# A change to a kernel

A Trainium2 kernel in raw Bass. Each change is traced through the code before it is run; then its result is given, and at the end why.

## The inputs

From the reference program:

~~~python
D_MODEL = 1024
BATCH = 1
SEQ = 256
DEPTH = 2
CONV_DIM = D_MODEL // 2
CONV_WIDTH = 31
POOL_WINDOWS = (2, 4, 8, 16)
N_POOL_GROUPS = len(POOL_WINDOWS)
POOL_DIM = D_MODEL // 2
POOL_GROUP_DIM = POOL_DIM // N_POOL_GROUPS
POOL_GROUP_OUT = D_MODEL // N_POOL_GROUPS
IN_SPLITS = (CONV_DIM, 2 * CONV_DIM, 2 * CONV_DIM + POOL_DIM, 2 * CONV_DIM + POOL_DIM + D_MODEL)
IN_COLS = 2 * CONV_DIM + POOL_DIM + 2 * D_MODEL
D_FF = 2816
N_EXPERTS = 8
TOP_K = 2
D_FF_EXPERT = 3584
RMS_EPS = 1e-6
LN_EPS = 1e-5
kernel_name = "hybrid_conv_pool_gated_moe_trunk"
_drawn_inputs = setup_inputs
def setup_inputs(seed: int = 0) -> dict:
    key = jax.random.key(seed)
    ks = iter(jax.random.split(key, 32))
    n_dense = (DEPTH + 1) // 2
    n_moe = DEPTH // 2
    f32 = jnp.float32
    def nrm(shape, scale):
        return jax.random.normal(next(ks), shape, f32) * scale
    def gain(shape):
        return 1.0 + 0.02 * jax.random.normal(next(ks), shape, f32)
    return {
        "x": nrm((BATCH, SEQ, D_MODEL), 1.0),
        "mix_norm": gain((DEPTH, D_MODEL)),
        "w_in": nrm((DEPTH, D_MODEL, IN_COLS), D_MODEL ** -0.5),
        "conv_dw": nrm((DEPTH, CONV_WIDTH, CONV_DIM), CONV_WIDTH ** -0.5),
        "conv_dw_b": nrm((DEPTH, CONV_DIM), 0.02),
        "conv_ln_g": gain((DEPTH, CONV_DIM)),
        "conv_ln_b": nrm((DEPTH, CONV_DIM), 0.02),
        "w_conv_out": nrm((DEPTH, CONV_DIM, D_MODEL), CONV_DIM ** -0.5),
        "w_pool": nrm((DEPTH, N_POOL_GROUPS, POOL_GROUP_DIM, POOL_GROUP_OUT), POOL_GROUP_DIM ** -0.5),
        "pool_scale": gain((DEPTH, D_MODEL)),
        "w_out": nrm((DEPTH, D_MODEL, D_MODEL), D_MODEL ** -0.5),
        "ffn_norm": gain((DEPTH, D_MODEL)),
        "dense_w_gate": nrm((n_dense, D_MODEL, D_FF), D_MODEL ** -0.5),
        "dense_w_up": nrm((n_dense, D_MODEL, D_FF), D_MODEL ** -0.5),
        "dense_w_down": nrm((n_dense, D_FF, D_MODEL), D_FF ** -0.5),
        "router_w": nrm((n_moe, D_MODEL, N_EXPERTS), D_MODEL ** -0.5),
        "moe_w_gate": nrm((n_moe, N_EXPERTS, D_MODEL, D_FF_EXPERT), D_MODEL ** -0.5),
        "moe_w_up": nrm((n_moe, N_EXPERTS, D_MODEL, D_FF_EXPERT), D_MODEL ** -0.5),
        "moe_w_down": nrm((n_moe, N_EXPERTS, D_FF_EXPERT, D_MODEL), D_FF_EXPERT ** -0.5),
        "final_norm": gain((D_MODEL,)),
    }
def setup_inputs(seed=0):
    import zlib
    import numpy as np
    out = dict(_drawn_inputs(seed))
    spreads = {}
    factors = {}
    for name, (base, spread) in spreads.items():
        noise = np.random.default_rng([zlib.crc32(name.encode()), seed]).standard_normal(out[name].shape)
        drawn = base * np.exp(spread * noise) if base else spread * noise
        out[name] = __import__('jax').numpy.asarray(drawn.astype(out[name].dtype))
    for name, factor in factors.items():
        out[name] = (out[name] * factor).astype(out[name].dtype)
    return out
~~~

## The kernel

This version passes the check below. Parts that the changes do not touch are left out, as marked.

~~~python
from contextlib import ExitStack
import numpy as np
import concourse.bass as bass
from concourse import mybir
ALU = mybir.AluOpType
ACT = mybir.ActivationFunctionType
AX_X = mybir.AxisListType.X
F32 = mybir.dt.float32
F32R = mybir.dt.float32r
I32 = mybir.dt.int32
P = 128
UNIT = 2048
# ... lines 13 to 15 left out
OVER = 3
# ... lines 17 to 20 left out
        self.per_item, self.n, self.item = per_item, {}, None
    def at(self, sem, n):
        per = self.per_item.get(sem.name, 0)
        return n if self.item is None or not per else self.item * per + n
    def next(self, sem, step=1):
        self.n[sem.name] = self.n.get(sem.name, 0) + step
        return self.at(sem, self.n[sem.name])
def trunk_kernel(nc, x, mix_norm, w_in, conv_dw, conv_dw_b, conv_ln_g, conv_ln_b, w_conv_out, w_pool, pool_scale,
                 w_out, ffn_norm, dense_w_gate, dense_w_up, dense_w_down, router_w, moe_w_gate, moe_w_up,
                 moe_w_down, final_norm, out):
    _, S, D = x.shape
    L = w_in.shape[0]
    TAPS, CD = conv_dw.shape[1:]
    GROUPS, GD, GO = w_pool.shape[1:]
    FD = dense_w_gate.shape[2]
    E, _, FE = moe_w_gate.shape[1:]
    TB = S // P
    KD = D // P
    CC = CD // P
    N = 512
    PAD = TAPS - 1
    WINDOWS = (2, 4, 8, 16)
    REACH = max(WINDOWS)
# ... lines 44 to 64 left out
    FC = FE // N
    DC = FD // N
# ... lines 67 to 86 left out
    def dense_units():
# ... lines 88 to 95 left out
        last = 4 * (DC - 1)
        return units + half + [column_unit(d, last, c) for c in (0, N)] + row_units(d, 4 * DC, 2)
    MIXER = 2 * 7 + 1 + 2 + 4
    STREAM = mixer_units(0) + dense_units() + mixer_units(1)
    U0 = len(STREAM)
    UI = FC * 6
    assert U0 == 2 * MIXER + 33 and U0 % SPLIT == 0 and UI % SPLIT == 0 and UI % RAW == 0
    def item_units(e):
# ... lines 104 to 106 left out
        for c in range(FC):
            units += slab_units(g, c * N) + slab_units(u, c * N)
            if c:
                units += row_units(d, (c - 1) * 4, 4)
# ... lines 111 to 118 stand in the diff
    ring_order = [(U0 + j) % RAW for j in range(RAW)] + list(range(RAW, PLACES))
    seldom = [place for turn, place in enumerate(ring_order) if turn not in (0, 4)]
    rest = [j for j in range(UI) if j not in OFTEN]
    assert len(rest) % len(seldom) == 0
# ... lines 123 to 139 left out
    for slot in range(PLACES):
        PER_ITEM[f"raw_landed{slot}"] = 16 * item_place.count(slot)
    def where(n, in_loop):
# ... lines 143 to 148 stand in the diff
        def sem(name):
            return ctx.enter_context(nc.semaphore(name))
        vecs = sb("vecs", [P, 56])
        small = sb("small", [P, 16])
        items = sb("items", [P, 8], I32)
# ... lines 154 to 157 left out
        xs = sb("xs", [P, TB, D])
        work = sb("work", [P, TB, D])
        hT_hi = sb("hT_hi", [P, KD, S], F32R)
        hT_lo = sb("hT_lo", [P, KD, S], F32R)
        tokA = sb("tokA", [P, TB, N])
        tokP = sb("tokP", [P, TB, N])
# ... lines 164 to 168 left out
        onehot, spreadT = sb("onehot", [P, TB, P], F32R), sb("spreadT", [P, TB, P], F32R)
        y_hi, y_lo = sb("y_hi", [P, D], F32R), sb("y_lo", [P, D], F32R)
# ... lines 171 to 185 left out
        def carve(*shape):
            n = int(np.prod(shape))
            flat = tap_prod[:, :, :].rearrange("p a b -> p (a b)")[:, carved[0]:carved[0] + n]
            carved[0] += n
            names = "abc"[:len(shape)]
            return flat.rearrange(f"p ({' '.join(names)}) -> p {' '.join(names)}", **dict(zip(names, shape)))
        ones = carve(P)
# ... lines 193 to 198 stand in the diff
        expert = carve(E)
        earlier = carve(E, E)
        over = carve(2, E)
        over_sum = carve(E, E)
        over_sel = carve(OVER, E)
        over_idx = carve(OVER, E)
        over_part = carve(OVER, TB, E)
# ... lines 206 to 218 stand in the diff
        act_lo = cT_lo[:, :].rearrange("p (b f t) -> p b f t", b=TB, f=4)
        late_hi = dT_hi[:, :].rearrange("p (b f t) -> p b f t", b=TB, f=4)
        late_lo = dT_lo[:, :].rearrange("p (b f t) -> p b f t", b=TB, f=4)
# ... lines 222 to 225 left out
        bank = [ctx.enter_context(nc.psum_tensor(f"bank{i}", [P, N], F32)) for i in range(8)]
        piece_landed = [sem(f"piece_landed{i}") for i in range(FIRST * PIECES)]
        raw_landed = [sem(f"raw_landed{i}") for i in range(PLACES)]
        hi_ready, lo_ready, unit_used = sem("hi_ready"), sem("lo_ready"), sem("unit_used")
        x_landed = [sem(f"x_landed{h}") for h in range(2)]
        vecs_landed, taps_landed, rw_landed = sem("vecs_landed"), sem("taps_landed"), sem("rw_landed")
        gain_landed, consts_ready, pool_step = sem("gain_landed"), sem("consts_ready"), sem("pool_step")
# ... lines 233 to 241 stand in the diff
        gates_ready, gate_p_scaled = sem("gates_ready"), sem("gate_p_scaled")
        uT_done, uT_ready, conv_step = sem("uT_done"), sem("uT_ready"), sem("conv_step")
        prod_ready, prod_added = sem("prod_ready"), sem("prod_added")
        pooled_done, dT_hi_ready, dT_ready = sem("pooled_done"), sem("dT_hi_ready"), sem("dT_ready")
        mean_done, centred, centred_sq, var_done = sem("mean_done"), sem("centred"), sem("centred_sq"), sem("var_done")
        std_ready, normed, silu_conv = sem("std_ready"), sem("normed"), sem("silu_conv")
        cT_ready = sem("cT_ready")
        yp_merged, yc_gated, merged_ready = sem("yp_merged"), sem("yc_gated"), sem("merged_ready")
        silu_ready, act_ready = sem("silu_ready"), sem("act_ready")
        actT_landed, actT_hi, actT_ready = sem("actT_landed"), sem("actT_hi"), sem("actT_ready")
        y_hi_ready, y_ready = sem("y_hi_ready"), sem("y_ready")
# ... lines 253 to 260 stand in the diff
        class MixerBanks:
            def __init__(self, low, high, x0, x1):
                self.low, self.high, self.x = low, high, x0 + x1
# ... lines 264 to 279 left out
        DENSE = DenseBanks(*MIX0.following())
# ... lines 281 to 293 left out
        def _(sp):
# ... lines 295 to 334 left out
            sp.wait_ge(tables_ready, 1)
            n_items = sp.value_load(items[0:1, 0:1], min_val=E, max_val=E + OVER)
            with sp.If(n_items > E):
                with sp.Fori(E, n_items) as i:
                    seen.item = i
# ... lines 340 to 349 stand in the diff
            steps = [0]
            def step(ins):
                steps[0] += 1
                ins.then_inc(pool_step, 1)
                pool.wait_ge(pool_step, steps[0])
            step(pool.memset(ident[:, :], 0.0))
            step(pool.affine_select(out=ident[:, :], in_=ident[:, :], compare_op=ALU.not_equal, fill=1.0, base=0,
                                    pattern=[[-1, P]], channel_multiplier=1))
# ... lines 358 to 361 left out
            pool.memset(small[:, 12:13], 0.0).then_inc(consts_ready, 1)
# ... lines 363 to 365 left out
            for g, w in enumerate(WINDOWS):
# ... lines 367 to 370 left out
                for band, cols in ((band_0, P + REACH), (band_1, P)):
                    step(pool.affine_select(out=band[:, g, :], in_=band[:, g, :], compare_op=ALU.is_ge, fill=0.0, base=0,
                                            pattern=[[1, cols]], channel_multiplier=-1))
                    step(pool.affine_select(out=band[:, g, :], in_=band[:, g, :], compare_op=ALU.is_ge, fill=0.0,
                                            base=w - 1, pattern=[[-1, cols]], channel_multiplier=1))
                    step(pool.tensor_tensor(band[:, g, 0:P], band[:, g, 0:P], ident[:, :], ALU.subtract))
            pool.memset(small[:, 12:13], 0.0).then_inc(consts_ready, 1)
            inverse_root()
            def router_constants():
                step(pool.memset(ones[:, :], 1.0))
                step(pool.affine_select(out=before[:, :], in_=ones[:, :], compare_op=ALU.is_gt, fill=0.0, base=0,
                                        pattern=[[1, P]], channel_multiplier=-1))
                step(pool.iota(slot_int[:, :], pattern=[[1, P]], base=0, channel_multiplier=0))
                step(pool.tensor_copy(slot_no[:, :], slot_int[:, :]))
                for e in range(E):
                    pool.memset(rev[:, :, e:e + 1], float(E - e))
                    pool.memset(expert[:, e:e + 1], float(e))
# ... lines 388 to 393 stand in the diff
            for l in range(L):
                for c, first, n, before_this in ADDS:
# ... lines 396 to 399 left out
                    pool.tensor_tensor(conv[:, c, :], part, tap_prod[:, (len(PRODUCTS) * l + n) % PRODS, :],
                                       ALU.add).then_inc(prod_added, 1)
                pool.wait_ge(gain_landed, seen.next(gain_landed, 16))
                pool.wait_ge(gates_ready, seen.next(gates_ready, 2 * TB))
                for h in range(2):
                    for b in range(TB):
                        pool.wait_ge(gates_ready, seen.next(gates_ready))
                        part = gate_p[:, b, h * N:(h + 1) * N]
                        pool.tensor_tensor(part, part, row_gain[:, h * N:(h + 1) * N], ALU.mult).then_inc(gate_p_scaled, 1)
                if l == L - 1:
# ... lines 410 to 438 stand in the diff
            unit = [0]
            def split_to(n):
                while unit[0] < n:
                    u = unit[0]
                    slot, landed, _ = where(u, seen.item is not None)
                    act.wait_ge(raw_landed[slot], seen.at(raw_landed[slot], landed))
                    if u >= SPLIT:
                        act.wait_ge(unit_used, seen.at(unit_used, u - SPLIT + 1))
                    width = unit_width(u)
                    act.activation(w_hi[:, u % SPLIT, 0:width], place[slot][:, 0:width], ACT.Copy).then_inc(hi_ready, 1)
                    unit[0] += 1
            def rstd(b):
                return small[:, 6 + b:7 + b]
# ... lines 452 to 454 left out
            def operand_block(k, dst, gain, block_of):
                scale = 1.0 if gain is None else vecs[:, gain + k:gain + k + 1]
# ... lines 457 to 464 left out
            def tap_products(l, n):
                while prods[0] < len(PRODUCTS) * l + n:
                    c, j = PRODUCTS[prods[0] - len(PRODUCTS) * l]
                    if prods[0] >= PRODS:
                        old_l, old = divmod(prods[0] - PRODS, len(PRODUCTS))
                        act.wait_ge(prod_added, len(ADDS) * old_l + PRODUCT_USED[old])
                    tap = taps[:, l, CC * j + c:CC * j + c + 1]
                    bias = vecs[:, V_CB + CC * l + c:V_CB + CC * l + c + 1] if j == 0 else 0.0
                    act.activation(tap_prod[:, prods[0] % PRODS, :], uT[:, c, j:j + S], ACT.Identity, scale=tap,
                                   bias=bias).then_inc(prod_ready, 1)
                    prods[0] += 1
# ... lines 476 to 509 left out
            def mixer(l, U, M):
# ... lines 511 to 514 left out
                def sigmoid_of_b(i, banks):
                    act.wait_ge(unit_used, seen.at(unit_used, U + 2 + 2 * i))
                    for b in range(TB):
                        act.activation(tokA[:, b, i * S:(i + 1) * S], bank[banks[b]][:, S:2 * S], ACT.Sigmoid,
                                       scale=rstd(b)).then_inc(sig_ready, 1)
                def u_columns(i):
                    act.wait_ge(uT_done, seen.next(uT_done))
                    act.activation(uT[:, 2 * i:2 * i + 2, PAD:], bank[M.u[i]][:, :].rearrange("p (c t) -> p c t", c=2),
                                   ACT.Copy).then_inc(uT_ready, 1)
# ... lines 524 to 528 left out
                tap_products(l, 7)
                if l == 0:
# ... lines 531 to 558 stand in the diff
                tap_products(l, 46)
                split_to(U + 15)
# ... lines 561 to 565 left out
                for i in range(2):
                    act.wait_ge(pooled_done, seen.next(pooled_done))
                    act.activation(dT_hi[:, 2 * i * S:2 * (i + 1) * S], bank[M.pooled[i]][:, :], ACT.Copy).then_inc(dT_hi_ready, 1)
                act.wait_ge(var_done, seen.next(var_done))
                act.activation(ln_std[:, :], bank[M.var][:, 0:S], ACT.Sqrt, bias=small[:, 13:14]).then_inc(std_ready, 1)
# ... lines 571 to 616 left out
            for k in (0, 1, 4, 5):
                if k % 2 == 0:
                    act.wait_ge(xT_done, seen.next(xT_done, 1 if k == 0 else 2))
                g = V_FFN + KD + k
                act.activation(hT[:, k, :], bank[R_X[k // 2]][:, (k % 2) * S:(k % 2 + 1) * S], ACT.Copy,
                               scale=vecs[:, g:g + 1]).then_inc(routerT_act, 1)
            act.wait_ge(x_ready, seen.next(x_ready, 2 * TB))
            for b in range(TB):
                sum_of_squares(b)
            act.wait_ge(logitsT_done, 1)
# ... lines 627 to 637 stand in the diff
                        act.wait_ge(tokT_landed, seen.next(tokT_landed))
# ... lines 639 to 652 stand in the diff
            act.wait_ge(diff_ready, seen.next(diff_ready))
# ... lines 654 to 675 stand in the diff
                    act.activation(tokA[:, 0, :], bank[0][:, :], ACT.Silu).then_inc(silu_ready, 1)
                split_to(U0 + UI - 1)
# ... lines 678 to 686 stand in the diff
        def _(dve):
            seen = Seen(PER_ITEM)
            unit = [0]
            steps = [0]
            def step(ins):
                steps[0] += 1
                ins.then_inc(dve_step, 1)
                dve.wait_ge(dve_step, steps[0])
            def split_to(n):
                while unit[0] < n:
                    u = unit[0]
                    dve.wait_ge(hi_ready, seen.at(hi_ready, pieces(u + 1)))
# ... lines 699 to 703 left out
            def rstd(b):
                return small[:, 6 + b:7 + b]
# ... lines 706 to 708 left out
            def operand_block(k, hi, lo, gain, block_of):
                scale = 1.0 if gain is None else vecs[:, gain + k:gain + k + 1]
# ... lines 711 to 901 left out
            def router_operand(k):
                if k % 2 == 0:
                    dve.wait_ge(xT_done, 2 * L * KD // 2 + k // 2 + 1)
                g = V_FFN + KD + k
                dve.tensor_scalar(hT[:, k, :], bank[R_X[k // 2]][:, (k % 2) * S:(k % 2 + 1) * S], vecs[:, g:g + 1], None,
                                  ALU.mult).then_inc(routerT_dve, 1)
            router_operand(2)
            router_operand(3)
            add_to_x(1, MIX1.out, all_of(U0))
            router_operand(6)
# ... lines 912 to 918 stand in the diff
            LG = bank[1][:, 0:TB * E].rearrange("p (b e) -> p b e", b=TB)
            dve.wait_ge(logits_done, seen.next(logits_done))
            def best(values, v, sel):
                step(dve.tensor_reduce(pair[:, v, :], values, AX_X, ALU.max))
                for b in range(TB):
                    ins = dve.scalar_tensor_tensor(route[:, CAND, b, :], values[:, b, :], pair[:, v, b:b + 1], rev[:, b, :],
                                                   ALU.is_equal, ALU.mult)
                step(ins)
                step(dve.tensor_reduce(pair[:, 2, :], r(CAND), AX_X, ALU.max))
                step(dve.tensor_tensor(r(sel), rev[:, :, :], per_e(pair[:, 2, :]), ALU.is_equal))
            best(LG, 0, SEL1)
# ... lines 930 to 941 stand in the diff
            slots, combs = table(slot_of, 1, E), table(comb_of, 1, E)
            dve.wait_ge(rank_done, seen.next(rank_done))
            dve.wait_ge(mask_ready, 1)
            step(dve.scalar_tensor_tensor(r(POS), bank[3][:, 0:TB * E].rearrange("p (b e) -> p b e", b=TB), -NOWHERE,
                                          r(MASK), ALU.add, ALU.mult))
            step(dve.tensor_scalar(slots, r(POS), NOWHERE, None, ALU.add))
            def gather_matrix(column):
# ... lines 949 to 956 stand in the diff
            step(dve.tensor_tensor(over_sum[:, :, :], earlier[:, :, :], over[:, 0, :].unsqueeze(1).to_broadcast([P, E, E]), ALU.mult))
            step(dve.tensor_reduce(over[:, 1, :], over_sum[:, :, :], AX_X, ALU.add))
            step(dve.tensor_reduce(over_val[:, N_OVER, 0:1], over[:, 0, :], AX_X, ALU.add))
            dve.tensor_scalar(items[:, 0:1], over_val[:, N_OVER, 0:1], float(E), None, ALU.add)
            for k in range(OVER):
                ins = dve.scalar_tensor_tensor(over_sel[:, k, :], over[:, 1, :], float(k), over[:, 0, :], ALU.is_equal, ALU.mult)
# ... lines 963 to 968 left out
            def overflow_sums(values):
                for k in range(OVER):
                    ins = dve.tensor_tensor(over_part[:, k, :, :], values, over_sel[:, k, :].unsqueeze(1).to_broadcast([P, TB, E]), ALU.mult)
# ... lines 972 to 983 left out
            def gathered_lo():
                for k in range(KD):
# ... lines 986 to 988 left out
                    dve.scalar_tensor_tensor(tokT_lo[:, k, :], bank[6 + k // 4][:, (k % 4) * P:(k % 4 + 1) * P],
                                             vecs[:, g:g + 1], tokT_hi[:, k, :].bitcast(F32), ALU.mult,
                                             ALU.subtract).then_inc(tokT_ready, 1)
            def rest_of_result():
                for h in range(2):
                    part = slice(h * N, (h + 1) * N)
                    dve.wait_ge(y_hi_ready, seen.next(y_hi_ready))
                    dve.tensor_tensor(y_lo[:, part], bank[4 + h][:, :], y_hi[:, part].bitcast(F32), ALU.subtract).then_inc(y_ready, 1)
            def add_scattered(b, column, banks):
                for h in range(2):
                    dve.wait_ge(scatter_done, seen.next(scatter_done))
                    part = xs[:, b, h * N:(h + 1) * N]
                    dve.scalar_tensor_tensor(part, bank[banks[h]][:, :], comb_of[:, bass.ds(column * TB + b, 1)], part,
                                             ALU.mult, ALU.add).then_inc(scatter_added, 1)
            def item_hidden_lo(slot=0):
                dve.wait_ge(actT_hi, seen.next(actT_hi))
# ... lines 1005 to 1040 stand in the diff
            dve.wait_ge(gain_landed, 16 * (L + 1))
            for b in range(TB):
                dve.wait_ge(sumsq_ready, seen.next(sumsq_ready))
                dve.tensor_scalar(small[:, 2 + b:3 + b], small[:, b:b + 1], 1.0 / D, RMS_EPS, ALU.mult, ALU.add).then_inc(meansq_ready, 1)
            for b in range(TB):
                dve.wait_ge(rstd_ready, seen.next(rstd_ready))
                dve.scalar_tensor_tensor(xs[:, b, :], xs[:, b, :], rstd(b), row_gain[:, :], ALU.mult,
                                         ALU.mult).then_inc(result_ready, 1)
        @block.tensor
        def _(pe):
# ... lines 1051 to 1055 left out
            def slab(U, a_hi, a_lo, banks, fresh=None, amid=None, between=None):
                for j in range(2):
# ... lines 1058 to 1060 left out
                    for b, dst in enumerate(banks):
                        for kk in range(4):
# ... lines 1063 to 1067 left out
                            last = product(dst, a_hi[:, k, b * P:(b + 1) * P], a_lo[:, k, b * P:(b + 1) * P],
# ... lines 1069 to 1075 left out
            def rows(U, units, a_hi, a_lo, dst, start, stop, between=None):
                for j in range(units):
                    pe.wait_ge(lo_ready, seen.at(lo_ready, pieces(U + j + 1)))
                    s = (U + j) % SPLIT
                    for b in range(len(dst)):
                        for kk in range(2):
                            for h in range(2):
                                w = slice(kk * D + h * N, kk * D + (h + 1) * N)
                                last = product(bank[dst[b][h]][:, :], a_hi(2 * j + kk, b), a_lo(2 * j + kk, b),
# ... lines 1085 to 1224 left out
            def last_rows(h):
                s = (U + 32) % SPLIT
                for b in range(TB):
                    for kk in range(2):
                        w = slice(kk * D + h * N, kk * D + (h + 1) * N)
                        last = product(bank[DENSE.out[h][b]][:, :], late_hi[:, b, kk, :], late_lo[:, b, kk, :],
# ... lines 1231 to 1243 left out
            for k in range(KD):
# ... lines 1245 to 1250 left out
                last = nc.tensor.matmul(bank[0][0:E, 0:S], rw[:, k, :], hT[:, k, :], start=k == 0, stop=k == KD - 1)
            last.then_inc(logitsT_done, 1)
            pe.wait_ge(logT_ready, 1)
            for b in range(TB):
                last = nc.tensor.transpose(bank[1][:, b * E:(b + 1) * E], logT[:, b * P:(b + 1) * P], ident[0:E, 0:E])
            last.then_inc(logits_done, 1)
            pe.wait_ge(consts_ready, 3)
            pe.wait_ge(mask_ready, seen.next(mask_ready))
            MASK = 4
            mask = route[:, MASK, :, :]
            nc.tensor.matmul(bank[3][:, 0:TB * E], before[:, :], mask.rearrange("p b e -> p (b e)"), start=True, stop=False)
# ... lines 1262 to 1278 stand in the diff
                    last.then_inc(tokT_landed, 1)
            def spread_transposes():
# ... lines 1281 to 1297 stand in the diff
                for c in range(FC):
                    g = U0 + max(0, 6 * c - 2)
                    if c:
                        pe.wait_ge(silu_ready, seen.at(silu_ready, dense_silu + c))
# ... lines 1302 to 1326 stand in the diff
        "w_out", "ffn_norm", "dense_w_gate", "dense_w_up", "dense_w_down", "router_w", "moe_w_gate", "moe_w_up",
        "moe_w_down", "final_norm"]
_OUTS = [((1, 256, 1024), "float32")]
# ... lines 1330 to 1346 left out
~~~

## The check

Each version is built for the chip and then run in the instruction-level simulator with its race detector on. The run must end, and the outputs must be finite and agree with the reference within bounds. A version can fail by a data race, a semaphore race, a deadlock, NaN or inf, wrong values, a read of memory that it has not written, or a refusal by the build. The simulator fills memory that was never written with NaN and refuses most reads of bytes that still belong to an earlier tile.

## Change 1, to the kernel above

~~~diff
--- before.py
+++ after.py
@@ -111,8 +111,8 @@
         return units + row_units(d, (FC - 1) * 4, 4)
     unit_width = lambda n: UNIT if n >= U0 else STREAM[n][0] * STREAM[n][1]
     PER_ITEM = dict(hi_ready=UI, lo_ready=UI, unit_used=UI, silu_ready=FC, act_ready=FC,
-                    actT_landed=FC, actT_hi=FC, actT_ready=FC, y_hi_ready=2, y_ready=2, onehot_ready=1,
-                    spreadT_landed=1, spreadT_ready=1, scatter_done=4, scatter_added=4, gather_done=2, rows_ready=2,
+                    actT_landed=FC, actT_hi=FC, actT_ready=FC, onehot_ready=1, index_done=1, index_ready=1,
+                    current_ready=1, y_scaled=2, gate_passed=2, scattered=16, rows_landed=16,
                     tokT_landed=2, tokT_hi_ready=KD, tokT_ready=KD)
     PLACES = RAW + 3
     OFTEN = {p: turn for turn, first in ((0, 0), (4, 4)) for p in (first, first + 9, first + 17, first + 25, first + 34)}
@@ -143,6 +143,8 @@
         if not in_loop:
             return place_of[n], landed_at[n], unit_before[n]
         return place_of[n], landed_at[n], unit_before[n + UI] - UI
+    xn_rows = nc.dram_tensor("xn_rows", [S, D], F32).ap()
+    sums = nc.dram_tensor("sums", [S + P, D], F32).ap()
     with ExitStack() as ctx:
         def sb(name, shape, dt=F32):
             return ctx.enter_context(nc.sbuf_tensor(name, shape, dt))
@@ -193,6 +195,7 @@
         before = carve(P)
         slot_no = carve(P)
         slot_int = carve(P).bitcast(I32)
+        row_no = carve(TB)
         logT = carve(S)[0:E, :]
         route = carve(8, TB, E)
         rev = carve(TB, E)
@@ -206,13 +209,18 @@
         over_val = carve(4, OVER)
         over_col = carve(OVER, TB)
         pair = carve(8, TB)
+        token = sb("token", [P, TB, 4], F32R)
+        found = sb("found", [P, 4])
+        next_rows, current_row = sb("next_rows", [P, 2], I32), sb("current_row", [P, 1], I32)
         slot_of = sb("slot_of", [P, TABLE * TB])
         comb_of = sb("comb_of", [P, TABLE * TB])
         vec_rows = work[:, 0, 0:P]
         tap_rows = work[:, 0, P:3 * P].rearrange("p (l c) -> p l c", l=L)
         sq = work[:, 1, :]
+        SLOT_ROW, MINUS_SLOT_ROW, NEXT_SHARE, SHARE = (small[:, i:i + 1] for i in range(8, 12))
+        xn = [t[:, :, :].rearrange("p b n -> p (b n)") for t in (tokA, tokP)]
         junk, tok_rows = gate_c[:, 0, :], gate_p[:, 0, :]
-        xn_hi, xn_lo = (t[:, :, :].rearrange("p (b k) s -> p b (k s)", b=TB) for t in (hT_hi, hT_lo))
+        y_rows = junk
         hT = work[:, :, :].rearrange("p b (k s) -> p (b k) s", s=S)
         ln_std, ln_rstd = sq[:, 0:S], sq[:, S:2 * S]
         act_hi = cT_hi[:, :].rearrange("p (b f t) -> p b f t", b=TB, f=4)
@@ -233,9 +241,10 @@
         vecT_done, vecs_ready = sem("vecT_done"), sem("vecs_ready")
         tapsT_done, taps_ready = sem("tapsT_done"), sem("taps_ready")
         result_ready, out_stored = sem("result_ready"), sem("out_stored")
+        gate_passed = sem("gate_passed")
         sumsq_ready, meansq_ready, rstd_ready = sem("sumsq_ready"), sem("meansq_ready"), sem("rstd_ready")
         first_xT_done = sem("first_xT_done")
-        xn_ready, xT_done, hT_hi_ready, hT_ready = sem("xn_ready"), sem("xT_done"), sem("hT_hi_ready"), sem("hT_ready")
+        xT_done, hT_hi_ready, hT_ready = sem("xT_done"), sem("hT_hi_ready"), sem("hT_ready")
         x_ready, dve_step = sem("x_ready"), sem("dve_step")
         left_done = sem("left_done")
         sig_ready, u_ready, p_ready = sem("sig_ready"), sem("u_ready"), sem("p_ready")
@@ -253,8 +262,10 @@
         routerT_act, routerT_dve, logitsT_done, logT_ready = sem("routerT_act"), sem("routerT_dve"), sem("logitsT_done"), sem("logT_ready")
         logits_done, diff_ready, probs_ready = sem("logits_done"), sem("diff_ready"), sem("probs_ready")
         mask_ready, rank_done, total_done, tables_ready = sem("mask_ready"), sem("rank_done"), sem("total_done"), sem("tables_ready")
-        xn_hi_ready = sem("xn_hi_ready")
-        onehot_ready, gather_done, rows_ready = sem("onehot_ready"), sem("gather_done"), sem("rows_ready")
+        xn_ready, xn_stored, x_stored = sem("xn_ready"), sem("xn_stored"), sem("x_stored")
+        onehot_ready, index_done, index_ready = sem("onehot_ready"), sem("index_done"), sem("index_ready")
+        found_ready, current_ready, y_scaled = sem("found_ready"), sem("current_ready"), sem("y_scaled")
+        scattered, rows_landed, sums_landed = sem("scattered"), sem("rows_landed"), sem("sums_landed")
         tokT_landed, tokT_hi_ready, tokT_ready = sem("tokT_landed"), sem("tokT_hi_ready"), sem("tokT_ready")
         spreadT_landed, spreadT_ready = sem("spreadT_landed"), sem("spreadT_ready")
         scatter_done, scatter_added = sem("scatter_done"), sem("scatter_added")
@@ -340,10 +351,32 @@
                     e = sp.value_load(items[0:1, bass.ds(i - (E - 1), 1)], min_val=0, max_val=E - 1)
                     for j, unit in enumerate(item_units(e)):
                         load(U0 + j, unit)
+            sp.wait_ge(scattered, n_items * 16)
+            for b in range(TB):
+                sp.dma_start(xs[:, b, :], sums[b * P:(b + 1) * P, :]).then_inc(sums_landed, 16)
             for b in range(TB):
                 sp.wait_ge(result_ready, b + 1)
                 sp.dma_start(out[0, b * P:(b + 1) * P, :], xs[:, b, :]).then_inc(out_stored, 16)
             sp.wait_ge(out_stored, 16 * TB)
+        def run_items(eng, seen, unit, item):
+            base = dict(seen.n)
+            item(0)
+            for name, n in seen.n.items():
+                assert n - base.get(name, 0) in (0, PER_ITEM.get(name, 0)), name
+            def loop_body(i):
+                seen.n = dict(base)
+                seen.item, unit[0] = i, U0
+                item(i)
+            with eng.Fori(1, E) as i:
+                loop_body(i)
+            seen.item = None
+            eng.wait_ge(tables_ready, 1)
+            n_items = eng.value_load(items[0:1, 0:1], min_val=E, max_val=E + OVER)
+            with eng.If(n_items > E):
+                with eng.Fori(E, n_items) as i:
+                    loop_body(i)
+            seen.n, seen.item = dict(base), n_items
+            return n_items
         @block.gpsimd
         def _(pool):
             seen = Seen(PER_ITEM)
@@ -388,6 +421,11 @@
                     if e:
                         pool.memset(earlier[:, e, 0:e], 1.0)
                     pool.memset(earlier[:, e, e:E], 0.0)
+                step(pool.iota(slot_int[:, 0:TB], pattern=[[P, TB]], base=0, channel_multiplier=1))
+                step(pool.tensor_copy(row_no[:, :], slot_int[:, 0:TB]))
+                step(pool.tensor_scalar(SLOT_ROW, row_no[:, 0:1], float(S), None, ALU.add))
+                pool.tensor_scalar(MINUS_SLOT_ROW, SLOT_ROW, -1.0, None, ALU.mult)
+                pool.memset(small[:, 14:15], 0.0)
                 pool.memset(slot_of[:, :], NOWHERE)
                 step(pool.memset(comb_of[:, :], 0.0))
                 pool.memset(small[:, 12:13], 0.0).then_inc(consts_ready, 1)
@@ -410,29 +448,31 @@
                     router_constants()
                 for _ in range(2 if l == 0 else 1):
                     inverse_root()
+            def gate_opened():
+                pool.tensor_tensor(small[:, 15:16], small[:, 14:15], small[:, 14:15], ALU.add).then_inc(gate_passed, 1)
+            def fetch_rows():
+                pool.indirect_dma_start(tok_rows, None, xn_rows, bass.IndirectOffsetOnAxis(ap=next_rows[:, 1:2], axis=0),
+                                        bounds_check=S - 1).then_inc(rows_landed, 16)
+            def item(i):
+                pool.wait_ge(gate_passed, seen.at(gate_passed, 1))
+                pool.wait_ge(y_scaled, seen.next(y_scaled, 2))
+                gate_opened()
+                pool.indirect_dma_start(sums, bass.IndirectOffsetOnAxis(ap=current_row[:, 0:1], axis=0), y_rows, None,
+                                        bounds_check=S + P - 1, compute_op=ALU.add).then_inc(scattered, 16)
+                pool.wait_ge(gate_passed, seen.next(gate_passed, 2))
+                pool.wait_ge(index_ready, seen.next(index_ready))
+                gate_opened()
+                fetch_rows()
+            pool.wait_ge(index_ready, seen.next(index_ready))
+            pool.wait_ge(xn_stored, 16 * TB)
+            fetch_rows()
+            pool.wait_ge(x_stored, 16 * TB)
+            gate_opened()
+            run_items(pool, seen, [0], item)
             for b in range(TB):
                 pool.wait_ge(meansq_ready, seen.next(meansq_ready))
                 pool.tensor_tensor(small[:, 6 + b:7 + b], small[:, 2 + b:3 + b], small[:, 4 + b:5 + b],
                                    ALU.pow).then_inc(rstd_ready, 1)
-        def run_items(eng, seen, unit, item):
-            base = dict(seen.n)
-            item(0)
-            for name, n in seen.n.items():
-                assert n - base.get(name, 0) in (0, PER_ITEM.get(name, 0)), name
-            def loop_body(i):
-                seen.n = dict(base)
-                seen.item, unit[0] = i, U0
-                item(i)
-            with eng.Fori(1, E) as i:
-                loop_body(i)
-            seen.item = None
-            eng.wait_ge(tables_ready, 1)
-            n_items = eng.value_load(items[0:1, 0:1], min_val=E, max_val=E + OVER)
-            with eng.If(n_items > E):
-                with eng.Fori(E, n_items) as i:
-                    loop_body(i)
-            seen.n, seen.item = dict(base), n_items
-            return n_items
         @block.scalar
         def _(act):
             seen = Seen(PER_ITEM)
@@ -531,28 +571,28 @@
                     act.dma_start(row_gain[:, :], pool_scale[0:1, :].to_broadcast([P, D])).then_inc(gain_landed, 16)
                     act.dma_start(rw[:, :, :], router_w[0].rearrange("(k p) e -> p k e", p=P)).then_inc(rw_landed, 16)
                 split_to(U + 6)
-                tap_products(l, 8)
+                tap_products(l, 10)
                 sigmoid_of_b(1, M.high)
                 split_to(U + 7)
                 u_columns(1)
-                tap_products(l, 11)
+                tap_products(l, 14)
                 split_to(U + 8)
-                tap_products(l, 15)
+                tap_products(l, 18)
                 gate_half(U + 6, 0, M.low)
                 split_to(U + 9)
-                tap_products(l, 20)
+                tap_products(l, 22)
                 split_to(U + 10)
-                tap_products(l, 24)
+                tap_products(l, 27)
                 gate_half(U + 8, 1, M.high)
                 split_to(U + 11)
-                tap_products(l, 29)
+                tap_products(l, 31)
                 split_to(U + 12)
-                tap_products(l, 33)
+                tap_products(l, 36)
                 gate_half(U + 10, 2, M.low)
                 split_to(U + 13)
-                tap_products(l, 38)
+                tap_products(l, 40)
                 split_to(U + 14)
-                tap_products(l, 42)
+                tap_products(l, 44)
                 act.wait_ge(unit_used, seen.at(unit_used, U + 12))
                 for b in range(TB):
                     act.activation(tokP[:, b, :], bank[M.high[b]][:, :], ACT.Copy, scale=rstd(b)).then_inc(p_ready, 1)
@@ -627,11 +667,12 @@
             act.activation(logT[:, :], bank[0][0:E, 0:S], ACT.Copy).then_inc(logT_ready, 1)
             act.wait_ge(rstd_ready, seen.next(rstd_ready))
             for b in range(TB):
-                act.activation(xn_hi[:, b, :], xs[:, b, :], ACT.Copy, scale=rstd(b)).then_inc(xn_hi_ready, 1)
-            def gathered_rows():
-                for h in range(2):
-                    act.wait_ge(gather_done, seen.next(gather_done))
-                    act.activation(tok_rows[:, h * N:(h + 1) * N], bank[6 + h][:, :], ACT.Copy).then_inc(rows_ready, 1)
+                act.activation(xn[b], xs[:, b, :], ACT.Copy, scale=rstd(b)).then_inc(xn_ready, 1)
+            act.wait_ge(xn_ready, TB)
+            for b in range(TB):
+                act.dma_start(xn_rows[b * P:(b + 1) * P, :], xn[b]).then_inc(xn_stored, 16)
+            for b in range(TB):
+                act.dma_start(sums[b * P:(b + 1) * P, :], xs[:, b, :]).then_inc(x_stored, 16)
             def gathered_hi():
                 for k in range(KD):
                     if k % 4 == 0:
@@ -639,14 +680,13 @@
                     g = V_FFN + KD + k
                     act.activation(tokT_hi[:, k, :], bank[6 + k // 4][:, (k % 4) * P:(k % 4 + 1) * P], ACT.Copy,
                                    scale=vecs[:, g:g + 1]).then_inc(tokT_hi_ready, 1)
-            def result_of_item():
+            def rows_of_item():
                 act.wait_ge(unit_used, seen.at(unit_used, U0))
+                act.wait_ge(current_ready, seen.next(current_ready))
+                if seen.item is not None:
+                    act.wait_ge(scattered, seen.at(scattered, 0))
                 for h in range(2):
-                    act.activation(y_hi[:, h * N:(h + 1) * N], bank[4 + h][:, :], ACT.Copy).then_inc(y_hi_ready, 1)
-            def scatter_matrix():
-                act.wait_ge(spreadT_landed, seen.next(spreadT_landed))
-                act.activation(spreadT[:, :, :], bank[3][:, 0:TB * P].rearrange("p (b t) -> p b t", b=TB),
-                               ACT.Copy).then_inc(spreadT_ready, 1)
+                    act.activation(y_rows[:, h * N:(h + 1) * N], bank[4 + h][:, :], ACT.Copy, scale=SHARE).then_inc(y_scaled, 1)
             def item_hidden_hi(slot=0):
                 act.wait_ge(actT_landed, seen.next(actT_landed))
                 act.activation(act_hi[:, slot, :, :], bank[2][:, :].rearrange("p (f t) -> p f t", f=4), ACT.Copy).then_inc(actT_hi, 1)
@@ -654,22 +694,18 @@
             act.activation(pair[:, 4, :], pair[:, 3, :], ACT.Sigmoid).then_inc(probs_ready, 1)
             act.activation(pair[:, 5, :], pair[:, 3, :], ACT.Sigmoid, scale=-1.0).then_inc(probs_ready, 1)
             split_to(U0 + 3)
-            seen.next(gather_done, 2)
+            act.wait_ge(xn_stored, 16 * TB)
             used_before = TB * (DC + 1)
             def item(i):
                 split_to(U0 + 1)
                 gathered_hi()
                 split_to(U0 + 3)
-                result_of_item()
+                rows_of_item()
                 for c in range(FC):
                     g = U0 + max(0, 6 * c - 2)
                     split_to(g + 4)
                     if c:
                         item_hidden_hi()
-                    if c == 3:
-                        scatter_matrix()
-                    if c == 5:
-                        gathered_rows()
                     split_to(g + 5)
                     act.wait_ge(unit_used, seen.at(unit_used, g + 2))
                     act.wait_ge(act_ready, seen.at(act_ready, used_before + c))
@@ -678,9 +714,12 @@
                 item_hidden_hi(1)
                 split_to(U0 + UI)
             run_items(act, seen, unit, item)
-            result_of_item()
+            act.wait_ge(unit_used, seen.at(unit_used, U0))
+            for h in range(2):
+                act.activation(y_hi[:, h * N:(h + 1) * N], bank[4 + h][:, :], ACT.Copy).then_inc(y_hi_ready, 1)
+            seen.item = None
             for b in range(TB):
-                act.wait_ge(scatter_added, seen.at(scatter_added, 2 * (b + 1)))
+                act.wait_ge(scatter_added, 2 * (b + 1))
                 act.activation(junk, xs[:, b, :], ACT.Square, accum_out=small[:, b:b + 1]).then_inc(sumsq_ready, 1)
                 act.wait_ge(sumsq_ready, seen.next(sumsq_ready))
         @block.vector
@@ -912,7 +951,6 @@
             router_operand(7)
             mean_squares()
             dve.wait_ge(consts_ready, 3)
-            dve.memset(spreadT[:, :, :].bitcast(F32), 0.0)
             per_e = lambda v: v.unsqueeze(2).to_broadcast([P, TB, E])
             CAND, SEL1, LG2, SEL2, MASK, POS, T1, T2 = range(8)
             r = lambda i: route[:, i, :, :]
@@ -930,12 +968,9 @@
             step(dve.scalar_tensor_tensor(r(LG2), r(SEL1), -3.0e38, LG, ALU.mult, ALU.add))
             best(r(LG2), 1, SEL2)
             dve.tensor_tensor(r(MASK), r(SEL1), r(SEL2), ALU.add).then_inc(mask_ready, 1)
-            def xn_rest(b):
-                dve.wait_ge(xn_hi_ready, seen.next(xn_hi_ready))
-                return dve.scalar_tensor_tensor(xn_lo[:, b, :], xs[:, b, :], rstd(b), xn_hi[:, b, :].bitcast(F32), ALU.mult,
-                                                ALU.subtract)
+            dve.tensor_copy(token[:, :, 0], row_no[:, :])
+            dve.tensor_scalar(token[:, :, 1], row_no[:, :], 0.0, 1.0, ALU.mult, ALU.add)
             dve.wait_ge(rstd_ready, seen.next(rstd_ready))
-            xn_rest(0)
             step(dve.tensor_tensor(pair[:, 2, :], pair[:, 0, :], pair[:, 1, :], ALU.subtract))
             dve.tensor_tensor(pair[:, 3, :], pair[:, 2, :], small[:, 6:8], ALU.mult).then_inc(diff_ready, 1)
             table = lambda t, i, n: t[:, i * TB:(i + n) * TB].rearrange("p (i b) -> p b i", b=TB)
@@ -949,8 +984,22 @@
                 for b in range(TB):
                     ins = dve.tensor_scalar(onehot[:, b, :], slot_no[:, :], slot_of[:, bass.ds(column * TB + b, 1)], None, ALU.is_equal)
                 return ins
-            gather_matrix(1)
-            xn_rest(1).then_inc(onehot_ready, 1)
+            gather_matrix(1).then_inc(onehot_ready, 1)
+            def shares(column):
+                part = comb_of[:, bass.ds(column * TB, TB)]
+                step(dve.tensor_copy(token[:, :, 2], part))
+                return dve.tensor_tensor(token[:, :, 3], part, token[:, :, 2].bitcast(F32), ALU.subtract)
+            def slot_rows():
+                dve.tensor_scalar(next_rows[:, 1:2], found[:, 0:1], 0.0, None, ALU.add)
+                step(dve.scalar_tensor_tensor(found[:, 1:2], found[:, 1:2], MINUS_SLOT_ROW, SLOT_ROW, ALU.mult, ALU.add))
+                dve.tensor_tensor(next_rows[:, 0:1], found[:, 0:1], found[:, 1:2], ALU.add).then_inc(index_ready, 1)
+            def read_found(n):
+                dve.wait_ge(index_done, seen.next(index_done))
+                step(dve.tensor_copy(found[:, 0:n], bank[3][:, 0:n]))
+            def next_share():
+                dve.tensor_tensor(NEXT_SHARE, found[:, 2:3], found[:, 3:4], ALU.add)
+            read_found(2)
+            slot_rows()
             N_OVER, HAS, SHIFT, INDEX = range(4)
             dve.wait_ge(total_done, 1)
             step(dve.tensor_scalar(over[:, 0, :], bank[2][:, 0:E], float(P), None, ALU.is_gt))
@@ -1005,36 +1054,45 @@
                 dve.tensor_tensor(act_lo[:, slot, :, :], bank[2][:, :].rearrange("p (f t) -> p f t", f=4),
                                   act_hi[:, slot, :, :].bitcast(F32), ALU.subtract).then_inc(actT_ready, 1)
             combination_table()
-            for h in range(2):
-                dve.wait_ge(gather_done, h + 1)
-                dve.tensor_copy(tok_rows[:, h * N:(h + 1) * N], bank[6 + h][:, :]).then_inc(rows_ready, 1)
+            dve.wait_ge(tables_ready, 1)
+            shares(1).then_inc(onehot_ready, 1)
+            dve.tensor_scalar(current_row[:, 0:1], SLOT_ROW, 0.0, None, ALU.add)
+            dve.memset(SHARE, 0.0).then_inc(current_ready, 1)
+            read_found(4)
+            next_share()
             split_to(U0 + 3)
             def item(i):
                 split_to(U0 + 1)
                 gathered_lo()
                 split_to(U0 + 3)
-                rest_of_result()
                 for c in range(FC):
                     g = U0 + max(0, 6 * c - 2)
                     split_to(g + 4)
                     if c:
                         item_hidden_lo()
-                    if c == 2:
-                        add_scattered(1, i, (6, 7))
                     if c == 3:
-                        dve.wait_ge(spreadT_landed, seen.next(spreadT_landed))
-                        gather_matrix(i + 2).then_inc(onehot_ready, 1)
+                        dve.wait_ge(scattered, seen.next(scattered, 16))
+                        dve.tensor_copy(SHARE, NEXT_SHARE)
+                        dve.tensor_copy(current_row[:, 0:1], next_rows[:, 0:1]).then_inc(current_ready, 1)
+                        gather_matrix(i + 2)
+                        shares(i + 2).then_inc(onehot_ready, 1)
                     split_to(g + (5 if c == 0 else 6 if c == FC - 1 else 7))
                     dve.wait_ge(silu_ready, seen.next(silu_ready))
                     dve.wait_ge(unit_used, seen.at(unit_used, g + 4))
                     dve.tensor_tensor(tokP[:, 0, :], bank[1][:, :], tokA[:, 0, :], ALU.mult).then_inc(act_ready, 1)
-                    if c == 1:
-                        add_scattered(0, i, (6, 7))
+                    if c == 4:
+                        read_found(4)
+                        next_share()
+                        slot_rows()
                 split_to(U0 + UI - 1)
                 item_hidden_lo(1)
                 split_to(U0 + UI)
             n_items = run_items(dve, seen, unit, item)
+            gather_matrix(n_items).then_inc(onehot_ready, 1)
+            dve.wait_ge(spreadT_landed, 1)
+            dve.tensor_copy(spreadT[:, :, :], bank[3][:, 0:TB * P].rearrange("p (b t) -> p b t", b=TB)).then_inc(spreadT_ready, 1)
             rest_of_result()
+            dve.wait_ge(sums_landed, 16 * TB)
             add_scattered(0, n_items, (6, 7))
             add_scattered(1, n_items, (0, 1))
             seen.item = None
@@ -1262,17 +1320,14 @@
             nc.tensor.matmul(bank[3][:, E:2 * E], ones[:, :], mask[:, 0, :], start=False, stop=True).then_inc(rank_done, 1)
             nc.tensor.matmul(bank[2][:, 0:E], ones[:, :], mask[:, 0, :], start=True, stop=False)
             nc.tensor.matmul(bank[2][:, 0:E], ones[:, :], mask[:, 1, :], start=False, stop=True).then_inc(total_done, 1)
-            def gather():
+            def find_rows(n):
                 pe.wait_ge(onehot_ready, seen.next(onehot_ready))
+                for b in range(TB):
+                    last = nc.tensor.matmul(bank[3][:, 0:n], onehot[:, b, :], token[:, b, 0:n], start=b == 0, stop=b == TB - 1)
+                last.then_inc(index_done, 1)
+            def gathered_transposes():
+                pe.wait_ge(rows_landed, seen.next(rows_landed, 16))
                 for h in range(2):
-                    for b in range(TB):
-                        for part in (xn_hi, xn_lo):
-                            last = nc.tensor.matmul(bank[6 + h][:, :], onehot[:, b, :], part[:, b, h * N:(h + 1) * N],
-                                                    start=b == 0 and part is xn_hi, stop=b == TB - 1 and part is xn_lo)
-                    last.then_inc(gather_done, 1)
-            def gathered_transposes():
-                for h in range(2):
-                    pe.wait_ge(rows_ready, seen.next(rows_ready))
                     for k in range(4):
                         last = nc.tensor.transpose(bank[6 + h][:, k * P:(k + 1) * P], tok_rows[:, (4 * h + k) * P:(4 * h + k + 1) * P],
                                                    ident[:, :])
@@ -1281,17 +1336,16 @@
                 for b in range(TB):
                     last = nc.tensor.transpose(bank[3][:, b * P:(b + 1) * P], onehot[:, b, :].bitcast(F32), ident[:, :])
                 last.then_inc(spreadT_landed, 1)
-            def scatter(b, banks, after=False):
+            def scatter(b, banks):
                 for h in range(2):
                     if b == 0:
                         pe.wait_ge(y_ready, seen.next(y_ready))
-                    elif after:
-                        pe.wait_ge(scatter_added, seen.next(scatter_added))
                     part = slice(h * N, (h + 1) * N)
                     nc.tensor.matmul(bank[banks[h]][:, :], spreadT[:, b, :], y_hi[:, part], start=True, stop=False)
                     nc.tensor.matmul(bank[banks[h]][:, :], spreadT[:, b, :], y_lo[:, part], start=False,
                                      stop=True).then_inc(scatter_done, 1)
-            gather()
+            find_rows(2)
+            find_rows(4)
             gathered_transposes()
             dense_silu = TB * (DC + 1)
             def item(i):
@@ -1302,25 +1356,20 @@
                     slab(g, tokT_hi, tokT_lo, low[:1], fresh=tokT_ready if c == 0 else None,
                          between=(lambda: hidden_transposes(1, 4, (2,))) if c else None)
                     slab(g + 2, tokT_hi, tokT_lo, low[1:])
-                    if c == 1:
-                        scatter(0, (6, 7))
-                    if c == 2:
-                        spread_transposes()
                     if c == 4:
-                        pe.wait_ge(scatter_added, seen.next(scatter_added, 2))
-                        pe.wait_ge(spreadT_ready, seen.next(spreadT_ready))
-                        gather()
+                        find_rows(4)
                     if c == 5:
                         gathered_transposes()
                     if c:
                         pe.wait_ge(actT_ready, seen.next(actT_ready))
                         rows(g + 4, 2, hidden(act_hi), hidden(act_lo), [(4, 5)], c == 1, False,
                              between=(lambda: hidden_transposes(1, 4, (2,))) if c == FC - 1 else None)
-                    if c == 1:
-                        scatter(1, (6, 7), after=True)
                 pe.wait_ge(actT_ready, seen.next(actT_ready))
                 rows(U0 + UI - 2, 2, lambda f, b: act_hi[:, 1, f, :], lambda f, b: act_lo[:, 1, f, :], [(4, 5)], False, True)
             run_items(pe, seen, [0], item)
+            pe.wait_ge(onehot_ready, seen.next(onehot_ready))
+            spread_transposes()
+            pe.wait_ge(spreadT_ready, 1)
             scatter(0, (6, 7))
             scatter(1, (0, 1))
 _INS = ["x", "mix_norm", "w_in", "conv_dw", "conv_dw_b", "conv_ln_g", "conv_ln_b", "w_conv_out", "w_pool", "pool_scale",
~~~

### Trace

1. The diff, in order.
- `PER_ITEM`: adds `index_done`, `index_ready`, `current_ready` at 1, `y_scaled` and `gate_passed` at 2, `scattered` and `rows_landed` at 16; drops `gather_done`, `rows_ready`, the spread entries' old use and `y_*`.
- DRAM `xn_rows` [256,1024] and `sums` [384,1024]; SBUF `token`, `found`, `next_rows`, `current_row`, `row_no`; columns 8 to 11 of `small`; `xn` over `tokA`/`tokP`; `y_rows` over `gate_c`.
- SP: waits `scattered`, reloads `xs` from `sums`. `run_items` moves up so that gpsimd can use it.
- gpsimd: constants, indirect scatter-add into `sums`, indirect fetch into `tok_rows`, gated by `gate_passed`.
- ACT: `tap_products` counts; `xn` stores; `rows_of_item` replaces `result_of_item`, `scatter_matrix` and `gathered_rows`.
- DVE: `shares`, `slot_rows`, `read_found`, `next_share`, some of them inside `item`; the per-item `add_scattered` goes.
- PE: `find_rows` into bank 3, `gathered_transposes` on `rows_landed`; the per-item scatter goes.

2. `gate_passed`. Before the loop there is one `gate_opened`, so the value is 1. Item 0 waits for 1, adds to 2, scatters, waits `seen.next(gate_passed, 2)` = 2, adds to 3. Item 1 waits 1·2+1 = 3; item 7 waits 15 and then 16. The counts are exact, and gpsimd uses no `step` inside its item.

3. `scattered`. Item i adds 16. ACT before item i waits `16·i`, DVE at c==3 waits `16·i+16`, SP waits `n_items * 16`. Can `y_rows` be overwritten under a scatter? ACT's wait for the previous scatter closes that; two accumulating DMAs are likewise apart, because the second needs `y_scaled` from after the first landed.

4. `rows_landed`. The prologue adds 16, PE waits 16. In item i PE waits 16i+32 at c==5 and gpsimd has added exactly that. Is `tok_rows` refilled while PE still transposes it? The fetch waits `index_ready`, which DVE raises after `index_done` from a `find_rows(4)` later in PE's order than the earlier transposes; the Trainium skill on TensorE states that MATMULs complete in program order. Closed.

5. `onehot_ready` and `index_done`. The prologue gives 2 of each: `gather_matrix(1)` and `shares(1)`, against `find_rows(2)` and `find_rows(4)`. Each item gives one. After the loop PE waits `n_items + 3`, DVE's last increment. The row data of item i uses column i+1; after the loop, column `n_items` is item n_items-1. Correct.

6. `SHARE` and `current_row`. Prologue: share 0, rows 256+p. Item 0 c==3 copies item 0's share and rows, used by item 1's `rows_of_item` on banks 4 and 5, which hold item 0's result. `current_ready`: ACT waits i+1. DVE overwrites them only after `scattered` for that item, so the DMA's offsets and ACT's scale are no longer in use.

7. Who writes `sums` rows 256 to 383 before the first scatter-add? ACT stores only `sums[b*P:(b+1)*P, :]` for b = 0, 1. Item 0 adds zeros to rows 256 to 383, and empty slots of later items go there as well. An accumulate reads its destination, so these rows are read unwritten. No load takes them: SP reads rows 0 to 255 only. So the output stays clean, though the access itself is suspect; whether the simulator objects to an accumulate onto them is not shown by the printed lines.

8. `xs` and the borrowed buffers. SP's reload follows `scattered`, which follows `x_stored`, so ACT's DMA out of `xs` is over. `tokA`/`tokP` are rewritten after ACT's `xn_stored` wait (DVE via `silu_ready`). `junk` at the end is written after `scatter_added`, behind `sums_landed`. These close.

9. DVE's `step` inside the loop. The printed text is
`steps[0] += 1`, `ins.then_inc(dve_step, 1)`, `dve.wait_ge(dve_step, steps[0])`.
The threshold is a Python integer fixed when the body is traced. `dve_step` is not in `PER_ITEM`, and `step` does not go through `seen.at`. The old `item` of DVE held no `step` at all: `gather_matrix`, `item_hidden_lo`, `add_scattered` and `gathered_lo` use none in their printed lines. The new one holds three: one in `shares`, one in `read_found`, one in `slot_rows`.

10. Run it by hand, with n steps before `item(0)`. Item 0 waits n+1, n+2, n+3: right. The body in `eng.Fori(1, E)` is traced once with thresholds n+4, n+5, n+6. At i=1 the counter is n+3 on entry: right. At i=2 it enters at n+6: `wait_ge(dve_step, n+4)` is met before the instruction it should wait for has finished. The same holds for i=3 through i=7, where entry is n+21 at the last. The overflow body has n+7 to n+9 against a counter at n+24.

11. Does something else order the pairs at i=2? In `shares`, `step(dve.tensor_copy(token[:, :, 2], part))` is followed directly by a `tensor_tensor` reading `token[:, :, 2]`; no other instruction or wait stands between. In `read_found`, `found[:, 0:n]` is written and `next_share` reads `found[:, 2:3]` next; the `index_done` wait is before the write, not after. In `slot_rows`, the rewritten `found[:, 1:2]` is read by the next instruction. The Trainium skill's VectorE page says that the DRAIN does not make a same-engine read-after-write safe and that AWS's compiler wants a semaphore there. Nothing closes these three.

12. Weighing. The protocol between engines is sound. The stale `dve_step` thresholds leave three read-after-write pairs on VectorE unordered in every iteration from i=2, on any schedule, which the race detector should report as a data race. Naming it a semaphore race is the second reading, since a wait is met by earlier increments. The unwritten rows of `sums` in step 7 are met earlier in time, but only possibly count. The forecast is a failure by a data race on `token` or `found`.

Verdict before the run: it fails with a data race (chance of passing: 13 in 100).

### Result

The version failed with a data race.

~~~text
RaceCondition: Single-core race (core 0)
READ(token) without proper synchronization with prior op WRITE(token) which is DVE instruction #633, but this READ is only synchronized with DVE instructions through #624.
Prior Instruction I-4123 : DVE TensorCopy out=[dt.float32r@token_set+2:[[8, 128], [4, 2]]] in=[dt.float32@comb_of_set:R[DVE_tmp_4124][[26, 128], [1, 2]]]  update:S[dve_step]++1
Current Instruction I-4127 : DVE TensorTensor wait:S[dve_step]>=44 out=[dt.float32r@token_set+3:[[8, 128], [4, 2]]] in=[dt.float32@comb_of_set:R[DVE_tmp_4124][[26, 128], [1, 2]], dt.float32@token_set+2:[[8, 128], [4, 2]]] op=AluOpType.subtract  update:S[onehot_ready]++1
~~~

## Trying a fix

Steps 9 to 11 found this fault. I-4123 is the tensor_copy into token[:, :, 2] in shares, and I-4127 is the tensor_tensor that reads it. I-4127 carries the fixed threshold dve_step>=44, so earlier iterations' increments satisfy it, and it is synchronized only through #624, not #633.

~~~diff
--- before.py
+++ after.py
@@ -112,5 +112,5 @@
     unit_width = lambda n: UNIT if n >= U0 else STREAM[n][0] * STREAM[n][1]
     PER_ITEM = dict(hi_ready=UI, lo_ready=UI, unit_used=UI, silu_ready=FC, act_ready=FC,
-                    actT_landed=FC, actT_hi=FC, actT_ready=FC, onehot_ready=1, index_done=1, index_ready=1,
+                    actT_landed=FC, actT_hi=FC, actT_ready=FC, dve_step=3, onehot_ready=1, index_done=1, index_ready=1,
                     current_ready=1, y_scaled=2, gate_passed=2, scattered=16, rows_landed=16,
                     tokT_landed=2, tokT_hi_ready=KD, tokT_ready=KD)
@@ -727,9 +727,7 @@
             seen = Seen(PER_ITEM)
             unit = [0]
-            steps = [0]
             def step(ins):
-                steps[0] += 1
                 ins.then_inc(dve_step, 1)
-                dve.wait_ge(dve_step, steps[0])
+                dve.wait_ge(dve_step, seen.next(dve_step))
             def split_to(n):
                 while unit[0] < n:
~~~

Each item makes three steps, so with n earlier ones the thresholds become 3i+n+1 to 3i+n+3, and all three pairs in shares, read_found and slot_rows are ordered in both loops. The assert in run_items checks the count of three; a step in a left-out helper would break it. No printed step follows the loops. The larger risk is the scatter-add onto unwritten rows 256 to 383 of sums. Chance of passing: 73 in 100.

The patched version passed the check.

The pass confirms the repair in the simulator only, since the patched version was not run on a chip. It cures the fault: each trip waits for its own increments, and no part of the change is given up. The build also bears out the count of three: a further `step` in a left-out helper would have failed the assert in `run_items`. The risk named for rows 256 to 383 of `sums` did not show.

## Why change 1 failed

The deciding rule comes from the message: a READ must be synchronised with the prior WRITE, even on one engine. Before the change, the printed lines of DVE's `item` called no `step`, so every printed threshold of `dve_step` was traced for code that runs once, where a fixed number is exact.

A chip is exposed too: the Trainium skill's VectorE page says that the DRAIN does not make a same-engine read-after-write safe, and no instruction stands between the pair. Not run.

The trace in hindsight. The verdict was right. Steps 9 to 11 decided it, and their arithmetic holds: n+4 to n+6 in the loop, entry at n+6 for i=2, at n+21 for i=7 and at n+24 for the overflow body, as do the `gate_passed`, `rows_landed` and `onehot_ready` totals of steps 2, 4 and 5. The three pairs of steps 11 and 12 are the nearest ones only: the first two instructions of `slot_rows` also read `found` behind the stale threshold of `read_found`, and the patch orders those reads too.

The step 7 doubt is settled for the simulator only: the patched version keeps the scatter-add onto rows 256 to 383 of `sums`, which no printed line writes beforehand, and it passes. Step 9 limited itself to printed lines for `gathered_lo` and did not name `split_to`, which is partly left out. The patched version's build supports both, because `run_items` accepts no more than three increments of `dve_step` in an item.

To carry over. When a helper that waits for a build-time running count is moved into a loop body traced once, compute its threshold against the semaphore's value on the second and third trips of that body. If the threshold does not grow from trip to trip by the increments that one trip makes, find what else orders each pair of accesses that the wait was meant to order.
